# Routing stage: three expert-choice batches instead of two, with rank, weight and slot-table work rescheduled on the tensor, vector and scalar engines

A Trainium2 kernel in raw Bass, reviewed for correctness before it was run.

## The reference

~~~python
import jax, jax.numpy as jnp
from jax import lax
import numpy as np
D_MODEL = 1024
BATCH = 1
SEQ = 1024
DEPTH = 1
DEC_BATCH = 1
DEC_SEQ = 64
PAST_LEN = 1024
CHUNK = 64
NORM_EPS = 1e-6
LOG_FLOOR = 1e-30
HG_HEADS = 4
HG_DK = 128
HG_DV = 128
HG_KW = HG_HEADS * HG_DK
HG_W = HG_HEADS * HG_DV
GLA_HEADS = 4
GLA_DK = 64
GLA_DV = 128
GLA_KW = GLA_HEADS * GLA_DK
GLA_W = GLA_HEADS * GLA_DV
GLA_GATE_RANK = 16
GLA_GATE_NORM = 16.0
IN_SPLITS = (HG_KW, HG_KW, HG_W, HG_W, GLA_KW, GLA_KW, GLA_W, GLA_W, GLA_GATE_RANK, D_MODEL, D_MODEL)
IN_COLS = sum(IN_SPLITS)
N_GROUPS = 4
EXPERTS_PER_GROUP = 8
N_EXPERTS = N_GROUPS * EXPERTS_PER_GROUP
TOPK_IN_GROUP = 2
D_EXPERT = 512
MOE_BLOCK = 128
kernel_name = 'hybrid_hgrn2_gla_hmoe_stream_step'
def rms_norm(x, g):
    xf = x.astype(jnp.float32)
    y = xf * lax.rsqrt(jnp.mean(xf * xf, axis=-1, keepdims=True) + NORM_EPS)
    return (y * g.astype(jnp.float32)).astype(x.dtype)
def gated_head_norm(o, g, gate):
    o = o.astype(jnp.float32)
    o = o * lax.rsqrt(jnp.mean(o * o, axis=-1, keepdims=True) + NORM_EPS) * g.astype(jnp.float32)
    return o * jax.nn.silu(gate.astype(jnp.float32))
def chunked_gated_linear_attention(q, k, v, log_a, s0):
    B, L, H, dk = q.shape
    dv = v.shape[-1]
    C = min(CHUNK, L)
    n = L // C
    def to_chunks(t):
        return t.astype(jnp.float32).reshape(B, n, C, H, t.shape[-1]).transpose(1, 0, 3, 2, 4)
    causal = jnp.tril(jnp.ones((C, C), dtype=bool))[:, :, None]
    causal_f = causal.astype(jnp.float32)
    def step(S, inp):
        qc, kc, vc, gc = inp
        b = jnp.cumsum(gc, axis=2)
        o_inter = jnp.einsum('bhtk,bhkv->bhtv', qc * jnp.exp(b), S)
        diff = b[:, :, :, None, :] - b[:, :, None, :, :]
        decay = jnp.exp(jnp.where(causal, diff, 0.0)) * causal_f
        scores = jnp.einsum('bhtk,bhsk,bhtsk->bhts', qc, kc, decay)
        o = o_inter + jnp.einsum('bhts,bhsv->bhtv', scores, vc)
        b_last = b[:, :, -1, :]
        S = jnp.exp(b_last)[..., None] * S + jnp.einsum(
            'bhsk,bhsv->bhkv', kc * jnp.exp(b_last[:, :, None, :] - b), vc)
        return S, o
    S, o = lax.scan(step, s0.astype(jnp.float32),
                    (to_chunks(q), to_chunks(k), to_chunks(v), to_chunks(log_a)))
    o = o.transpose(1, 0, 3, 2, 4).reshape(B, L, H, dv)
    return o, S
def token_mixer(h, s_hg, s_gla, lb, w_in, hg_onorm, w_gk2, b_gk, gla_onorm, w_br_a, w_br_b, w_out):
    B, L, _ = h.shape
    split_at = np.cumsum(IN_SPLITS)[:-1].tolist()
    hq, hf, hi, hog, gq, gk, gv, gog, glr, ga, gb = jnp.split(h @ w_in, split_at, axis=-1)
    def heads(t, n_h):
        return t.reshape(B, L, n_h, -1)
    z = heads(hf, HG_HEADS).astype(jnp.float32)
    lbh = lb.reshape(HG_HEADS, HG_DK)
    f = lbh + (1.0 - lbh) * jax.nn.sigmoid(z)
    log_f = jnp.log(jnp.maximum(f, LOG_FLOOR))
    k_hg = (1.0 - lbh) * jax.nn.sigmoid(-z)
    q_hg = jax.nn.silu(heads(hq, HG_HEADS).astype(jnp.float32)) * (HG_DK ** -0.5)
    o_hg, s_hg_new = chunked_gated_linear_attention(q_hg, k_hg, heads(hi, HG_HEADS), log_f, s_hg)
    o_hg = gated_head_norm(o_hg, hg_onorm, heads(hog, HG_HEADS)).reshape(B, L, HG_W).astype(h.dtype)
    log_g = jax.nn.log_sigmoid((glr @ w_gk2 + b_gk).astype(jnp.float32)) / GLA_GATE_NORM
    q_gla = heads(gq, GLA_HEADS).astype(jnp.float32) * (GLA_DK ** -0.5)
    o_gla, s_gla_new = chunked_gated_linear_attention(
        q_gla, heads(gk, GLA_HEADS), heads(gv, GLA_HEADS), heads(log_g, GLA_HEADS), s_gla)
    o_gla = gated_head_norm(o_gla, gla_onorm, heads(gog, GLA_HEADS)).reshape(B, L, GLA_W).astype(h.dtype)
    merged = jax.nn.sigmoid(ga) * (o_hg @ w_br_a) + jax.nn.sigmoid(gb) * (o_gla @ w_br_b)
    return merged @ w_out, s_hg_new.astype(s_hg.dtype), s_gla_new.astype(s_gla.dtype)
def routed_experts(xf, eid, wts, w_gate, w_up, w_down):
    T, D = xf.shape
    A = T * TOPK_IN_GROUP
    flat_e = eid.reshape(A).astype(jnp.int32)
    order = jnp.argsort(flat_e)
    sorted_e = flat_e[order]
    counts = jnp.zeros((N_EXPERTS,), jnp.int32).at[flat_e].add(1)
    starts = jnp.cumsum(counts) - counts
    padded = (counts + MOE_BLOCK - 1) // MOE_BLOCK * MOE_BLOCK
    pad_end = jnp.cumsum(padded)
    pad_start = pad_end - padded
    dest = pad_start[sorted_e] + jnp.arange(A, dtype=jnp.int32) - starts[sorted_e]
    n_blocks = -(-A // MOE_BLOCK) + N_EXPERTS
    buf = jnp.zeros((n_blocks * MOE_BLOCK, D), xf.dtype).at[dest].set(xf[order // TOPK_IN_GROUP])
    block_e = jnp.minimum(
        jnp.searchsorted(pad_end, jnp.arange(n_blocks, dtype=jnp.int32) * MOE_BLOCK, side='right'),
        N_EXPERTS - 1)
    def expert_block(args):
        xb, e = args
        return (jax.nn.silu(xb @ w_gate[e]) * (xb @ w_up[e])) @ w_down[e]
    yb = lax.map(expert_block, (buf.reshape(n_blocks, MOE_BLOCK, D), block_e)).reshape(-1, D)
    y_assign = jnp.zeros((A, D), yb.dtype).at[order].set(yb[dest])
    return jnp.einsum('tkd,tk->td', y_assign.reshape(T, TOPK_IN_GROUP, D), wts.astype(yb.dtype))
def hierarchical_moe(h, w_rg, b_rg, w_re, b_re, w_e_gate, w_e_up, w_e_down):
    B, L, D = h.shape
    xf = h.reshape(B * L, D)
    p_group = jax.nn.softmax((xf @ w_rg + b_rg).astype(jnp.float32), axis=-1)
    gp, gi = lax.top_k(p_group, 1)
    le = (xf @ w_re + b_re).astype(jnp.float32).reshape(-1, N_GROUPS, EXPERTS_PER_GROUP)
    le_sel = jnp.take_along_axis(le, gi[:, :, None], axis=1)[:, 0]
    ve, ie = lax.top_k(jax.nn.softmax(le_sel, axis=-1), TOPK_IN_GROUP)
    wts = gp * ve / jnp.sum(ve, axis=-1, keepdims=True)
    eid = gi * EXPERTS_PER_GROUP + ie
    y = routed_experts(xf, eid, wts, w_e_gate, w_e_up, w_e_down)
    return y.reshape(B, L, D).astype(h.dtype)
def run_trunk(x, c, s_hg_all, s_gla_all, lbs, w_ada, b_ada, norm_mix, norm_ffn, w_in, hg_onorm,
              w_gk2, b_gk, gla_onorm, w_br_a, w_br_b, w_out, w_rg, b_rg, w_re, b_re,
              w_e_gate, w_e_up, w_e_down, norm_final):
    new_hg, new_gla = [], []
    for l in range(DEPTH):
        mod = jax.nn.silu(c) @ w_ada[l] + b_ada[l]
        sh1, sc1, g1, sh2, sc2, g2 = jnp.split(mod[:, None, :], 6, axis=-1)
        h = rms_norm(x, norm_mix[l]) * (1.0 + sc1) + sh1
        m, s_hg, s_gla = token_mixer(h, s_hg_all[l], s_gla_all[l], lbs[l], w_in[l], hg_onorm[l],
                                     w_gk2[l], b_gk[l], gla_onorm[l], w_br_a[l], w_br_b[l], w_out[l])
        x = x + g1 * m
        h = rms_norm(x, norm_ffn[l]) * (1.0 + sc2) + sh2
        x = x + g2 * hierarchical_moe(h, w_rg[l], b_rg[l], w_re[l], b_re[l],
                                      w_e_gate[l], w_e_up[l], w_e_down[l])
        new_hg.append(s_hg)
        new_gla.append(s_gla)
    return rms_norm(x, norm_final), jnp.stack(new_hg), jnp.stack(new_gla)
def setup_inputs(seed: int = 0) -> dict:
    key = jax.random.key(seed)
    ks = jax.random.split(key, 32)
    f32 = jnp.float32
    def nrm(k, shape, scale):
        return jax.random.normal(k, shape, f32) * scale
    D = D_MODEL
    return {
        'x_prompt': nrm(ks[0], (BATCH, SEQ, D), 1.0),
        'x_sample': nrm(ks[1], (DEC_BATCH, DEC_SEQ, D), 1.0),
        'c_prompt': nrm(ks[2], (BATCH, D), 1.0),
        'c_sample': nrm(ks[3], (DEC_BATCH, D), 1.0),
        'state_hgrn': nrm(ks[4], (DEPTH, DEC_BATCH, HG_HEADS, HG_DK, HG_DV), 0.5),
        'state_gla': nrm(ks[5], (DEPTH, DEC_BATCH, GLA_HEADS, GLA_DK, GLA_DV), 2.0),
        'w_ada': nrm(ks[6], (DEPTH, D, 6 * D), 0.5 * D ** -0.5),
        'b_ada': nrm(ks[7], (DEPTH, 6 * D), 0.02),
        'norm_mix': 1.0 + nrm(ks[8], (DEPTH, D), 0.02),
        'norm_ffn': 1.0 + nrm(ks[9], (DEPTH, D), 0.02),
        'w_in': nrm(ks[10], (DEPTH, D, IN_COLS), D ** -0.5),
        'hg_lb': nrm(ks[11], (DEPTH, HG_KW), 0.5),
        'hg_onorm': 1.0 + nrm(ks[12], (DEPTH, HG_DV), 0.02),
        'w_gk2': nrm(ks[13], (DEPTH, GLA_GATE_RANK, GLA_KW), GLA_GATE_RANK ** -0.5),
        'b_gk': nrm(ks[14], (DEPTH, GLA_KW), 0.1),
        'gla_onorm': 1.0 + nrm(ks[15], (DEPTH, GLA_DV), 0.02),
        'w_br_a': nrm(ks[16], (DEPTH, HG_W, D), HG_W ** -0.5),
        'w_br_b': nrm(ks[17], (DEPTH, GLA_W, D), GLA_W ** -0.5),
        'w_out': nrm(ks[18], (DEPTH, D, D), D ** -0.5),
        'w_rg': nrm(ks[19], (DEPTH, D, N_GROUPS), D ** -0.5),
        'b_rg': nrm(ks[20], (DEPTH, N_GROUPS), 0.01),
        'w_re': nrm(ks[21], (DEPTH, D, N_EXPERTS), D ** -0.5),
        'b_re': nrm(ks[22], (DEPTH, N_EXPERTS), 0.01),
        'w_e_gate': nrm(ks[23], (DEPTH, N_EXPERTS, D, D_EXPERT), D ** -0.5),
        'w_e_up': nrm(ks[24], (DEPTH, N_EXPERTS, D, D_EXPERT), D ** -0.5),
        'w_e_down': nrm(ks[25], (DEPTH, N_EXPERTS, D_EXPERT, D), D_EXPERT ** -0.5),
        'norm_final': 1.0 + nrm(ks[26], (D,), 0.02),
    }
def reference(x_prompt, x_sample, c_prompt, c_sample, state_hgrn, state_gla, w_ada, b_ada, norm_mix,
              norm_ffn, w_in, hg_lb, hg_onorm, w_gk2, b_gk, gla_onorm, w_br_a, w_br_b, w_out, w_rg, b_rg,
              w_re, b_re, w_e_gate, w_e_up, w_e_down, norm_final):
    sm = jax.nn.softmax(hg_lb.astype(jnp.float32), axis=0)
    lbs = jnp.clip(jnp.cumsum(sm, axis=0) - sm[0], 0.0, 1.0)
    weights = (w_ada, b_ada, norm_mix, norm_ffn, w_in, hg_onorm, w_gk2, b_gk, gla_onorm, w_br_a, w_br_b,
               w_out, w_rg, b_rg, w_re, b_re, w_e_gate, w_e_up, w_e_down, norm_final)
    bp = x_prompt.shape[0]
    s_hg0 = jnp.zeros((DEPTH, bp, HG_HEADS, HG_DK, HG_DV), x_prompt.dtype)
    s_gla0 = jnp.zeros((DEPTH, bp, GLA_HEADS, GLA_DK, GLA_DV), x_prompt.dtype)
    y_prompt, hg_prompt, gla_prompt = run_trunk(x_prompt, c_prompt, s_hg0, s_gla0, lbs, *weights)
    y_sample, hg_sample, gla_sample = run_trunk(x_sample, c_sample, state_hgrn, state_gla, lbs, *weights)
    return (y_prompt, y_sample, hg_prompt, gla_prompt, hg_sample, gla_sample)
_drawn_inputs = setup_inputs
def setup_inputs(seed=0):
    import zlib
    import numpy as np
    out = dict(_drawn_inputs(seed))
    spreads = {}
    factors = {'state_hgrn': 8.0,
     'norm_ffn': 5.388,
     'hg_onorm': 8.0,
     'gla_onorm': 8.0,
     'b_rg': 8.0,
     'b_re': 8.0,
     'norm_final': 2.776}
    for name, (base, spread) in spreads.items():
        noise = np.random.default_rng([zlib.crc32(name.encode()), seed]).standard_normal(out[name].shape)
        drawn = base * np.exp(spread * noise) if base else spread * noise
        out[name] = __import__('jax').numpy.asarray(drawn.astype(out[name].dtype))
    for name, factor in factors.items():
        out[name] = (out[name] * factor).astype(out[name].dtype)
    return out
~~~

## The kernel before

This version passed the check below.

Parts that the change does not touch are left out, as marked.

~~~python
from contextlib import ExitStack
import numpy as np
import concourse.bass as bass
from concourse import mybir
F32 = mybir.dt.float32
F32R = mybir.dt.float32r
BF16 = mybir.dt.bfloat16
I32 = mybir.dt.int32
U32 = mybir.dt.uint32
ALU = mybir.AluOpType
ACT = mybir.ActivationFunctionType
AX = mybir.AxisListType
P = 128
D = 1024
KD = D // P
T_PROMPT = 1024
T_SAMPLE = 64
T = T_PROMPT + T_SAMPLE
NT = T_PROMPT // P
TILES = [(i * P, P) for i in range(NT)] + [(T_PROMPT, T_SAMPLE)]
COLS = [(0, 364), (364, 364), (728, 360)]
DV = 128
HG_HEADS, HG_DK = 4, 128
GLA_HEADS, GLA_DK, RANK = 4, 64, 16
IN_COLS = 5648
Q_HG, Z_HG, V_HG, G_HG, Q_GLA, K_GLA, V_GLA, G_GLA, LR, GATE_A, GATE_B = (
    0, 512, 1024, 1536, 2048, 2304, 2560, 3072, 3584, 3600, 4624)
EPS = 1e-6
LOG_FLOOR = float(np.log(np.float32(1e-30)))
HALVES = (64, 32, 16, 8, 4, 2, 1)
NL = len(HALVES)
START = 20
MERGED_AT = 229344 - 8 * KD * T
# ... lines 34 to 44 left out
class Stage:
    def __init__(self, nc, name):
        self.nc, self.name, self.ctx, self.sems, self.soft, self.starts = nc, name, ExitStack(), [], [], {}
    def __enter__(self):
        self.ctx.__enter__()
# ... lines 50 to 52 left out
    def sb(self, name, shape, dtype=F32, side="left"):
        self.starts[name] = -(-self.nc.sbuf_base // 32) * 32
        return self.ctx.enter_context(self.nc.sbuf_tensor(f"{self.name}_{name}", shape, dtype, side=side))
    def over(self, name, other, start, shape, dtype=F32):
        return self.nc.alloc_sbuf_tensor_at(f"{self.name}_{name}", shape, dtype, offset=self.starts[other] + start)
    def psum(self, name, shape, dtype=F32):
        return self.ctx.enter_context(self.nc.psum_tensor(f"{self.name}_psum_{name}", shape, dtype))
    def sem(self, name):
        s = self.nc.alloc_semaphore(f"{self.name}_{name}")
        self.sems.append(s)
        return s
    def soft_sem(self, name):
        s = self.nc.alloc_semaphore(f"{self.name}_{name}")
        self.soft.append(s)
        return s
    def block(self):
# ... lines 69 to 71 left out
    def clear(self):
        self.nc.clear_and_free_semaphores(self.sems + self.soft)
        self.nc.all_engine_barrier()
def raise_to_start(sp, stage):
# ... lines 76 to 81 left out
def condition(nc, a, mod_d, h_hi, h_lo, ident):
    AC = 512
    NA = 6 * D // AC
    FIRST = 2 * D // AC
# ... lines 86 to 291 left out
def mixers(nc, a, h, h_hi, h_lo, m_hi, m_lo, merged, ident, mix_d, gate_d, outs, consts):
    UNITS = [("gla", 0), ("gla", 1), ("hg", 0), ("hg", 1), ("hg", 2), ("hg", 3)]
    NU, NC = len(UNITS), len(COLS)
    SUB = [2 if kind == "gla" else 1 for kind, _ in UNITS]
    NS = [(NT + 1) * n for n in SUB]
    HG = [kind == "hg" for kind, _ in UNITS]
    NX = [4 if kind == "gla" else 2 for kind, _ in UNITS]
    AX_ = [2 if kind == "gla" else 1 for kind, _ in UNITS]
    def total(per, u):
        return sum(per[:u])
    N_HG = [total([int(x) for x in HG], u) for u in range(NU + 1)]
    J0, X0, H0, G0 = ([total(per, u) for u in range(NU + 1)] for per in (NS, [NT * n for n in SUB], SUB, NX))
    N_GLA = [u - N_HG[u] for u in range(NU + 1)]
# ... lines 305 to 321 left out
    def filled(u, j):
        groups = filling(u)
        if u + 1 == NU:
            return [g for some in groups[j:j + 1] for g in some]
        now = groups[-(-len(groups) * j // NS[u]):-(-len(groups) * (j + 1) // NS[u])]
        return [g for some in now for g in some]
    order = [((0, name), c) for name in first(0) for c in range(NC)]
    for u_ in range(NU):
        order += [((u_, name), c) for name in middle(u_) for c in range(NC)] + [g for some in filling(u_) for g in some]
    loads = [b for b, c in order if c == 0 and b[1] != "logit"]
    place = {g: i for i, g in enumerate(order)}
    load_no = {b: i for i, b in enumerate(loads)}
    def filled_by(u, name):
        of = u if name[0] == "x" else u + 1
        return next(j for j in range(NS[u]) if ((of, name), NC - 1) in filled(u, j))
    masks, eps = consts["masks"], consts["eps"]
    with Stage(nc, "x") as s:
# ... lines 339 to 386 left out
        NB, LAST, MIX_ROWS = KD // 2, HG_HEADS - 1, [4, 5, 6, 7, 0, 1, 2]
        bank_a, bank_b = [p_sc[:, 0], p_sc[:, 1], p_o[:, 1]], [p_proj[:, 0], p_proj[:, 1], p_o[:, 0]]
        starts = {kind: a[name].rearrange("l b h k v -> (l b h k) v") for kind, name in (("hg", "state_hgrn"), ("gla", "state_gla"))}
        def kept(u, name):
            return (place[(u, name), NC - 1] + 1)
        def out_landed(u, sub):
            return 16 * (sum(1 for n in SUB[:u] if n > sub))
        @block.sync
        def _(sp):
            sp.dma_start(lr_w[:, :, :], w_cols[:, :, LR:LR + RANK]).then_inc(lr_in, 16)
            sp.dma_start(gk2[:, :], a["w_gk2"][0]).then_inc(lr_in, 16)
            sp.dma_start(b_gk[:, :], a["b_gk"].rearrange("l (u p) -> p (l u)", p=P), allow_slow_non_contiguous=True).then_inc(lr_in, 16)
            for n, (u, name) in enumerate(loads):
                col = column(u, name)
                if n >= 2:
                    reach(sp, w_lo_done, n - 1)
                sp.dma_start(w[:, n % 2], w_cols[:, :, col:col + P]).then_inc(w_in[n % 2], 16)
            def branch_weights(i):
                n = len(loads) + i
                sp.wait_ge(w_lo_done, n - 1)
                for half in range(2):
# ... lines 408 to 416 left out
            gate_rows(0)
            sp.wait_ge(proj_done, len(order))
            sp.wait_ge(o_out[0], out_landed(NU - 1, 0))
            for n, row in enumerate(MIX_ROWS):
                sp.dma_start(land[:, row, :], mix_d[row]).then_inc(land_in[n // NB], 16)
            branch_weights(2)
# ... lines 423 to 432 left out
        def _(pool):
# ... lines 434 to 438 left out
            nc.gpsimd.tensor_tensor(lr_lo[:, :, :], lr_w[:, :, :], lr_hi[:, :, :].bitcast(F32), ALU.subtract).then_inc(lr_split, 1)
            for n in range(len(loads)):
                reach(pool, w_in[n % 2], 16 * (n // 2 + 1))
                if n >= 2:
                    reach(pool, proj_done, place[loads[n - 2], NC - 1] + 1)
                nc.gpsimd.tensor_copy(w_hi[:, n % 2], w[:, n % 2]).then_inc(w_hi_done, 1)
            def branch_high(i):
                n = len(loads) + i
                pool.wait_ge(w_in[n % 2], 16 * (len(loads) // 2 + 2 * (i // 2 + 1)))
                if i < 2:
                    pool.wait_ge(proj_done, place[loads[n - 2], NC - 1] + 1)
                else:
                    pool.wait_ge(a_done, (i - 1) * NC)
                nc.gpsimd.tensor_copy(w_hi[:, n % 2], w[:, n % 2]).then_inc(w_hi_done, 1)
            branch_high(0)
            branch_high(1)
            for n, row in enumerate(MIX_ROWS):
                pool.wait_ge(land_in[n // NB], 16 * NB if n < NB else 16 * (len(MIX_ROWS) - NB))
                nc.gpsimd.tensor_copy(h_hi[:, row, :], land[:, row, :]).then_inc(mix_hi_done, 1)
            for i in range(2, KD):
                branch_high(i)
        @block.tensor
        def _(pe):
            def project(u, name, c):
                c0, n = COLS[c]
                e = place[(u, name), c]
                reach(pe, proj_kept, e - 1)
                if name == "logit":
# ... lines 467 to 533 left out
            def branch_product(i, row, c, out, start, stop):
                c0, n = COLS[c]
                slot = (len(loads) + i) % 2
                return split_matmul(nc, out[:, 0:n], (w_hi[:, slot, row, :], w_lo[:, slot, row, :]),
                                    (h_hi[:, row, c0:c0 + n], h_lo[:, row, c0:c0 + n]), start, stop)
            def branch_b(i, c):
                pe.wait_ge(w_lo_done, len(loads) + i + 1)
                if i:
                    pe.wait_ge(b_gated, (i - 1) * NC + c + 1)
                elif c < 2:
                    pe.wait_ge(proj_kept, len(order))
                else:
                    pe.wait_ge(o_kept, J0[NU])
# ... lines 547 to 566 left out
            pe.wait_ge(lr_split, 2)
            for c, (c0, n) in enumerate(COLS):
                if c:
                    reach(pe, lr_kept, c)
# ... lines 571 to 578 left out
            for u in range(NU):
                for n_, name in enumerate(middle(u)):
                    for c in range(NC):
                        project(u, name, c)
# ... lines 583 to 619 left out
        def _(act):
            nc.scalar.preload_act_table_set("natural_log_exp_and_others")
            def keep(u, name, c):
                c0, n = COLS[c]
                e = place[(u, name), c]
                if name[0] == "x" and c == 0:
                    xi = G0[u] + int(name[1])
# ... lines 627 to 740 left out
            def states_out(u):
                kind, i = UNITS[u]
                prompt, sample = outs[kind]
                for dst, slot, last in ((prompt, 0, NT), (sample, 3, NT + 1)):
                    reach(act, state_ready, u * (NT + 1) + last)
                    act.dma_start(dst[i * P:(i + 1) * P, :], state[:, slot, :]).then_inc(state_out, 16)
            for c, (c0, n) in enumerate(COLS):
                reach(act, lr_done, c + 1)
                nc.scalar.activation(lr[:, c0:c0 + n], p_tok[0:RANK, 0:n], ACT.Copy).then_inc(lr_kept, 1)
# ... lines 750 to 756 left out
            for u in range(NU):
                kind, i = UNITS[u]
                two = bool(u) and SUB[u - 1] == 2
                if HG[u]:
                    decay_key(u)
# ... lines 762 to 793 left out
                if u:
                    output_out(u - 1, 0)
                if two:
                    square(u - 1, 1)
                if u:
                    gate_x_out(u - 1, NX[u - 1] - 1)
                gate_x(u, 0)
                rest = middle(u)[2:]
                for n_, name in enumerate(rest):
                    keep(u, name, 0)
                    if n_ == 0:
                        ends(u)
                        if two:
                            rstd_part(u - 1, 1, 0)
                    keep(u, name, 1)
                    if n_ == 0:
                        gate_x_out(u, 0)
                        if two:
                            rstd_part(u - 1, 1, 1)
                    if n_ == 1 and two:
                        output_out(u - 1, 1)
                    if name == "g1":
                        gate_g_exp(u, 0)
                    keep(u, name, 2)
                    if n_ == 0 and two:
                        rstd_part(u - 1, 1, 2)
                        rstd(u - 1, 1)
# ... lines 821 to 851 left out
            square(u, 0)
            for c, (c0, n) in enumerate(COLS):
                act.wait_ge(ms_done, H0[u] * NC + c + 1)
                nc.scalar.activation(t1[:, c0:c0 + n], (p_u if c == 1 else p_tok)[:, 0:n], ACT.Ln, bias=eps[:, :]).then_inc(rstd_ln, 1)
                act.wait_ge(rstd_ln, H0[u] * NC + c + 1)
                nc.scalar.activation(t1[:, c0:c0 + n], t1[:, c0:c0 + n], ACT.Exp, scale=-0.5).then_inc(last_exp, 1)
            for c, (c0, n) in enumerate(COLS):
                act.wait_ge(last_ready, c + 1)
                nc.scalar.activation(h_hi[:, LAST, c0:c0 + n], v[0][:, c0:c0 + n], ACT.Copy).then_inc(last_hi, 1)
            gate_x_out(u, NX[u] - 1)
            states_out(u)
            for i in range(KD):
                for c, (c0, n) in enumerate(COLS):
                    if i + 1 == KD:
                        act.wait_ge(piece_done, i * NC + c + 1)
# ... lines 867 to 872 left out
        def _(dve):
            V = nc.vector
# ... lines 875 to 974 left out
            def next_low():
                nonlocal low_no
                n = low_no
                if n == len(loads) + KD:
                    return
                reach(dve, w_hi_done, n + 1)
# ... lines 981 to 1025 left out
            for u in range(NU):
                two = bool(u) and SUB[u - 1] == 2
                reach(dve, b_done, (NT + 1) * (u + 1))
                reach(dve, sc_done, J0[u])
# ... lines 1030 to 1063 left out
                ends(u)
                if two:
                    output(u - 1, 1)
                next_low()
# ... lines 1068 to 1099 left out
                if u + 1 < NU:
                    decay_sum(u + 1)
            for n in range(NB, len(MIX_ROWS)):
                mix_low(n)
            last_output(0)
# ... lines 1105 to 1108 left out
            last_low(2)
            gate_x(NU - 1, NX[NU - 1] - 1)
            for i in range(KD):
                dve.wait_ge(gate_in[i % 2], 32 * (i // 2 + 1))
                for c in range(NC):
                    gate_b(i, c)
                if i:
                    merged_low(i - 1, 0, T)
                for c in range(NC):
                    gate_a(i, c)
                    if c == 0:
                        next_low()
                    if i + 1 == KD and c:
                        merged_low(i, *COLS[c - 1])
            merged_low(KD - 1, *COLS[NC - 1])
def rstd_newton(V, eng, q, done, n0):
    V.tensor_scalar(q[:, 3:4], q[:, 0:1], EPS, q[:, 2:3], ALU.add, ALU.mult).then_inc(done, 1)
    reach(eng, done, n0 + 1)
    V.tensor_scalar(q[:, 4:5], q[:, 3:4], q[:, 2:3], -0.5, ALU.mult, ALU.mult).then_inc(done, 1)
    reach(eng, done, n0 + 2)
    V.tensor_scalar(q[:, 5:6], q[:, 4:5], 1.5, q[:, 2:3], ALU.add, ALU.mult).then_inc(done, 1)
    reach(eng, done, n0 + 3)
def out_router(nc, a, mod_d, x2_d, h2_d, m_hi, m_lo, ident, consts, route, early):
    NTT = NT + 1
    eid, pos, wts, m_all = route["eid"], route["pos"], route["wts"], route["m_all"]
    with Stage(nc, "o") as s:
        w = s.sb("w", [P, 4, D])
        w_hi, w_lo = s.sb("w_hi", [P, KD, D], F32R), s.sb("w_lo", [P, KD, D], F32R)
        rows = s.sb("rows", [P, 2, 3, D])
        x, x2, h2 = s.sb("x", [P, 2, D]), s.sb("x2", [P, 2, D]), s.sb("h2", [P, 2, D])
        hT = s.sb("hT", [P, KD, P])
        stat = s.sb("stat", [P, 2, 8])
        w_r, b_r = s.sb("w_r", [P, KD, 36]), s.sb("b_r", [P, 36])
        m_tile, m_before = s.sb("m_tile", [P, NTT, NE], BF16), s.sb("m_before", [P, NE], BF16)
        tri_b, ones_b = s.sb("tri_b", [P, P], BF16), s.sb("ones_b", [P, P], BF16)
        p_m, p_h = s.psum("m", [P, 2, D]), s.psum("h", [P, KD, P])
        at, digits = s.sb("at", [P, 2, 2, P], BF16), s.sb("digits", [P, 2, 2, 2, NE], BF16)
        BATCHES = [(0, 6), (6, NTT)]
        p_l, p_r = s.psum("l", [P, 512]), s.psum("r", [P, 512])
        at_ready, table_done, tri_in = s.sem("at_ready"), s.sem("table_done"), s.sem("tri_in")
        w_in = [s.sem(f"w_in{i}") for i in range(4)]
        x_in, x2_out, h2_out = ([s.sem(f"{name}{i}") for i in range(2)] for name in ("x_in", "x2_out", "h2_out"))
        w_hi_done, w_lo_done = s.sem("w_hi_done"), s.sem("w_lo_done")
        rows_in, rows_scaled, small_in, ready = s.sem("rows_in"), s.sem("rows_scaled"), s.sem("small_in"), s.sem("ready")
        m_done, m_gated, x2_ready, sumsq, rstd_act, rstd_dve = (
            s.sem("m_done"), s.sem("m_gated"), s.sem("x2_ready"), s.sem("sumsq"), s.sem("rstd_act"), s.sem("rstd_dve"))
        h2_scaled, h2_ready, h2_turned, hT_ready, logits_done = (
            s.sem("h2_scaled"), s.sem("h2_ready"), s.sem("h2_turned"), s.sem("hT_ready"), s.sem("logits_done"))
        routed, gap_ready, gap_exp, diff_ready, ratio_ready = (
            s.sem("routed"), s.sem("gap_ready"), s.sem("gap_exp"), s.sem("diff_ready"), s.sem("ratio_ready"))
        logits_kept, hot_ready, rank_done = s.sem("logits_kept"), s.sem("hot_ready"), s.sem("rank_done")
        block = s.block()
        w_out = a["w_out"].rearrange("l (k p) c -> p (l k) c", p=P)
        spare, used = w[:, :, :].rearrange("p a c -> p (a c)"), 0
        def scratch(*shape):
            nonlocal used
            used += int(np.prod(shape))
            names = "abc"[:len(shape)]
            return spare[:, used - int(np.prod(shape)):used].rearrange(
                f"p ({' '.join(names)}) -> p {' '.join(names)}", **dict(zip(names[1:], shape[1:])))
        lg, tsum, counted = scratch(NTT, 36), scratch(2, NE), scratch(NE)
        gmax, gsum, group, best, first, second, ratio, den, g8 = (scratch(NTT, 1) for _ in range(9))
        gap, cand_g, one_g = (scratch(NTT, 4) for _ in range(3))
        picked = scratch(NTT * 4, 8).rearrange("p (t g) e -> p t g e", g=4)
        sel, below, cand, one_e = (scratch(NTT, 8) for _ in range(4))
        hot = scratch(NTT * 2, NE).rearrange("p (t k) e -> p t k e", k=2)
        ranked = scratch(NTT * 2, NE).rearrange("p (t k) e -> p t k e", k=2)
        def x_rows(t):
            t0, n = TILES[t]
            return (a["x_prompt"][0, t0:t0 + n, :] if t < NT else a["x_sample"][0]), n
        @block.sync
        def _(sp):
            sp.dma_start(h2[:, 0, 0:P], a["shapes"][:, NMASK + P + 4 * (NT + 1):]).then_inc(tri_in, 16)
            for k in range(KD):
                if k >= 4:
                    reach(sp, w_lo_done, k - 3)
                sp.dma_start(w[:, k % 4, :], w_out[:, k, :]).then_inc(w_in[k % 4], 16)
            for g in range(2):
                for i, part in enumerate((2, 4, 3)):
                    sp.dma_start(rows[:, g, i, :], mod_d[g:g + 1, part * D:(part + 1) * D].partition_broadcast(P)).then_inc(rows_in, 16)
            sp.dma_start(x2[:, 0, :], a["norm_ffn"].partition_broadcast(P)).then_inc(rows_in, 16)
# ... lines 1190 to 1219 left out
        def _(pool):
            nc.gpsimd.memset(m_before[:, :], 0.0).then_inc(ready, 1)
            nc.gpsimd.memset(ones_b[:, :], 1.0).then_inc(ready, 1)
            pool.wait_ge(tri_in, 16)
# ... lines 1224 to 1227 left out
        @block.scalar
        def _(act):
            nc.scalar.preload_act_table_set("natural_log_exp_and_others")
            for k in range(KD):
                reach(act, w_in[k % 4], 16 * (k // 4 + 1))
                nc.scalar.activation(w_hi[:, k, :], w[:, k % 4, :], ACT.Copy).then_inc(w_hi_done, 1)
            def statistic(t):
                n = TILES[t][1]
                q = stat[0:n, t % 2]
                reach(act, x2_ready, t + 1)
                if t == 0:
                    act.wait_ge(ready, 6)
                if t >= 2:
                    reach(act, h2_ready, t - 1)
                    reach(act, h2_turned, t - 1)
                    reach(act, h2_out[t % 2], 16 * (t // 2))
                nc.scalar.activation(h2[0:n, t % 2, :], x2[0:n, t % 2, :], ACT.Square, scale=float(D) ** -0.5,
                                     accum_out=q[:, 0:1]).then_inc(sumsq, 1)
                reach(act, sumsq, t + 1)
                nc.scalar.activation(q[:, 1:2], q[:, 0:1], ACT.Ln, bias=consts["eps"][0:n, :]).then_inc(rstd_act, 1)
                reach(act, rstd_act, 2 * t + 1)
                nc.scalar.activation(q[:, 2:3], q[:, 1:2], ACT.Exp, scale=-0.5).then_inc(rstd_act, 1)
            def keep_turned(t):
                n = TILES[t][1]
                reach(act, h2_turned, t + 1)
                if t:
                    reach(act, logits_done, t)
                nc.scalar.activation(hT[:, :, 0:n], p_h[:, :, 0:n], ACT.Copy).then_inc(hT_ready, 1)
            def soft(b):
                ta, tb = BATCHES[b]
                reach(act, gap_ready, b + 1)
                nc.scalar.activation(gap[:, ta:tb], gap[:, ta:tb], ACT.Exp).then_inc(gap_exp, 1)
                reach(act, diff_ready, b + 1)
                nc.scalar.activation(ratio[:, ta:tb], second[:, ta:tb], ACT.Exp).then_inc(ratio_ready, 1)
            for t in range(NTT):
                statistic(t)
                keep_turned(t)
                if t == BATCHES[0][1]:
                    soft(0)
            soft(1)
        @block.vector
        def _(dve):
            V = nc.vector
            steps = 0
            def step(ins):
                nonlocal steps
                ins.then_inc(routed, 1)
                steps += 1
                reach(dve, routed, steps)
            def residual(t):
                n, g = TILES[t][1], int(t == NT)
                reach(dve, m_done, t + 1)
                if t >= 2:
                    reach(dve, x2_out[t % 2], 16 * (t // 2))
                V.tensor_tensor(x2[0:n, t % 2, :], p_m[0:n, t % 2, :], rows[0:n, g, 0, :], ALU.mult).then_inc(m_gated, 1)
                reach(dve, m_gated, t + 1)
                reach(dve, x_in[t % 2], 16 * (t // 2 + 1))
                V.tensor_tensor(x2[0:n, t % 2, :], x2[0:n, t % 2, :], x[0:n, t % 2, :], ALU.add).then_inc(x2_ready, 1)
            def norm(t):
                n, g = TILES[t][1], int(t == NT)
                q = stat[0:n, t % 2]
                reach(dve, rstd_act, 2 * t + 2)
                rstd_newton(V, dve, q, rstd_dve, 3 * t)
                V.scalar_tensor_tensor(out=h2[0:n, t % 2, :], in0=x2[0:n, t % 2, :], scalar=q[:, 5:6], in1=rows[0:n, g, 1, :],
                                       op0=ALU.mult, op1=ALU.mult).then_inc(h2_scaled, 1)
                reach(dve, h2_scaled, t + 1)
                V.tensor_tensor(h2[0:n, t % 2, :], h2[0:n, t % 2, :], rows[0:n, g, 2, :], ALU.add).then_inc(h2_ready, 1)
            def keep_logits(t):
                n = TILES[t][1]
                reach(dve, logits_done, t + 1)
                V.tensor_tensor(lg[0:n, t, :], p_l[0:n, 0:36], b_r[0:n, :], ALU.add).then_inc(logits_kept, 1)
            def choose(b):
                ta, tb = BATCHES[b]
                m = tb - ta
                count = consts["count"]
                def of(x):
                    return x[:, ta:tb]
# ... lines 1305 to 1336 left out
                V.tensor_tensor(of(m_tile), of(hot)[:, :, 0, :], of(hot)[:, :, 1, :], ALU.add).then_inc(hot_ready, 1)
            def weigh(b):
                ta, tb = BATCHES[b]
                m = tb - ta
                reach(dve, gap_exp, b + 1)
                step(V.tensor_reduce(gsum[:, ta:tb], gap[:, ta:tb], AX.X, ALU.add))
                reach(dve, ratio_ready, b + 1)
                step(V.scalar_tensor_tensor(out=den[:, ta:tb], in0=ratio[:, ta:tb], scalar=1.0, in1=gsum[:, ta:tb],
                                            op0=ALU.add, op1=ALU.mult))
                step(V.reciprocal(wts[:, ta:tb, 0:1], den[:, ta:tb]))
                step(V.tensor_tensor(wts[:, ta:tb, 1:2], wts[:, ta:tb, 0:1], ratio[:, ta:tb], ALU.mult))
                reach(dve, rank_done, b + 1)
                ranks = p_r[:, 0:NTT * NE].rearrange("p (t e) -> p t e", e=NE)[:, ta:tb]
                step(V.tensor_tensor(ranked[:, ta:tb], hot[:, ta:tb], ranks.unsqueeze(2).broadcast_to([P, m, 2, NE]), ALU.mult))
                step(V.tensor_reduce(pos[:, ta:tb, :], ranked[:, ta:tb], AX.X, ALU.add))
            def count_tiles(out, tb):
                step(V.tensor_reduce(counted, m_tile[:, 0:tb, :].rearrange("p t e -> p e t"), AX.X, ALU.add))
                step(V.tensor_copy(out, counted))
            def place(t):
                n = TILES[t][1]
                if t >= 2:
                    reach(dve, table_done, t - 1)
                for k in range(2):
                    V.tensor_scalar(at[0:n, t % 2, k, :], consts["slots"][0:n, :], pos[0:n, t, k:k + 1], None, ALU.is_equal)
                V.tensor_tensor(digits[0:n, t % 2], hot[0:n, t].unsqueeze(2).broadcast_to([n, 2, 2, NE]),
                                consts["digits"][0:n, t].unsqueeze(3).broadcast_to([n, 2, 2, NE]), ALU.mult).then_inc(at_ready, 1)
            def add_table(b):
                placed = p_r[:, 384:384 + 2 * NE].rearrange("p (a e) -> p a e", e=NE)
                reach(dve, table_done, BATCHES[b][1])
                if b:
                    step(V.tensor_tensor(tsum[:, :, :], tsum[:, :, :], placed, ALU.add))
                else:
                    step(V.tensor_copy(tsum[:, :, :], placed))
            for k in range(KD):
                reach(dve, w_hi_done, k + 1)
                V.tensor_tensor(w_lo[:, k, :], w[:, k % 4, :], w_hi[:, k, :].bitcast(F32), ALU.subtract).then_inc(w_lo_done, 1)
            dve.wait_ge(rows_in, 112)
            for g in range(2):
                V.scalar_tensor_tensor(out=rows[:, g, 1, :], in0=rows[:, g, 1, :], scalar=1.0, in1=x2[:, 0, :],
                                       op0=ALU.add, op1=ALU.mult).then_inc(rows_scaled, 1)
            dve.wait_ge(rows_scaled, 2)
            dve.wait_ge(small_in, 64)
            dve.wait_ge(ready, 6)
            first_end = BATCHES[0][1]
            for t in range(NTT):
                residual(t)
                norm(t)
                if t:
                    keep_logits(t - 1)
                if t == first_end:
                    choose(0)
                if t == first_end + 1:
                    weigh(0)
                    for i in range(first_end):
                        place(i)
                    add_table(0)
            keep_logits(NT)
            count_tiles(m_before[:, :], first_end)
            choose(1)
            weigh(1)
            for i in range(first_end, NTT):
                place(i)
            step(V.memset(m_tile[TILES[NT][1]:P, NT, :], 0.0))
            count_tiles(m_all[:, :], NTT)
            add_table(1)
            step(V.scalar_tensor_tensor(out=tsum[:, 0, :], in0=tsum[:, 0, :], scalar=64.0, in1=tsum[:, 1, :],
                                        op0=ALU.mult, op1=ALU.add))
            step(V.tensor_scalar(tsum[:, 1, :], tsum[:, 0, :], -1.0, float(EMPTY), ALU.mult, ALU.add))
            step(V.tensor_copy(route["tbl"][:, :], tsum[:, 1, :]))
            step(V.tensor_scalar(route["src"][:, :], route["tbl"][:, :], 1, None, ALU.logical_shift_right))
        @block.tensor
        def _(pe):
            def project(t, half):
                t0, n = TILES[t]
                c = 512 * half
                if t >= 2 and half == 0:
                    reach(pe, m_gated, t - 1)
                for k in range(KD):
                    if t == 0 and c == 0:
                        reach(pe, w_lo_done, k + 1)
                    m = split_matmul(nc, p_m[0:n, t % 2, c:c + 512], (m_hi[:, k, t0:t0 + n], m_lo[:, k, t0:t0 + n]),
                                     (w_hi[:, k, c:c + 512], w_lo[:, k, c:c + 512]), k == 0, k == KD - 1)
                if half:
                    m.then_inc(m_done, 1)
            def turn(t):
                n = TILES[t][1]
                reach(pe, h2_ready, t + 1)
                if t:
                    reach(pe, hT_ready, t)
                for k in range(KD):
                    m = nc.tensor.transpose(p_h[:, k, 0:n], h2[0:n, t % 2, k * P:(k + 1) * P], ident[0:n, 0:n])
                m.then_inc(h2_turned, 1)
            def logits(t):
                n = TILES[t][1]
                reach(pe, hT_ready, t + 1)
                if t:
                    reach(pe, logits_kept, t)
                else:
                    pe.wait_ge(small_in, 64)
                for k in range(KD):
                    m = nc.tensor.matmul(p_l[0:n, 0:36], hT[:, k, 0:n], w_r[:, k, :], start=(k == 0), stop=(k == KD - 1))
                m.then_inc(logits_done, 1)
            def rank(b):
                ta, tb = BATCHES[b]
                reach(pe, hot_ready, b + 1)
                if b == 0:
                    pe.wait_ge(ready, 6)
                else:
                    reach(pe, table_done, ta)
                for t in range(ta, tb):
                    n = TILES[t][1]
                    out = p_r[:, t * NE:(t + 1) * NE]
                    m = nc.tensor.matmul(out, tri_b[0:n, :], m_tile[0:n, t, :], start=True, stop=(t == 0))
                    if ta:
                        m = nc.tensor.matmul(out, ones_b[:, :], m_before[:, :], start=False, stop=(t == ta))
                    for i in range(ta, t):
                        m = nc.tensor.matmul(out, ones_b[:, :], m_tile[:, i, :], start=False, stop=(i == t - 1))
                m.then_inc(rank_done, 1)
            def table(t, b):
                n = TILES[t][1]
                ta, tb = BATCHES[b]
                reach(pe, at_ready, t + 1)
                for k in range(2):
                    m = nc.tensor.matmul(p_r[:, 384:384 + 2 * NE], at[0:n, t % 2, k, :], digits[0:n, t % 2, k].rearrange("p a e -> p (a e)"),
                                         start=(t == ta and k == 0), stop=(t == tb - 1 and k == 1))
                m.then_inc(table_done, 1)
            for t in range(2):
                for half in range(2):
                    project(t, half)
            for t in range(NTT):
                turn(t)
                if t + 2 < NTT:
                    project(t + 2, 0)
                logits(t)
                if t + 2 < NTT:
                    project(t + 2, 1)
                if t == BATCHES[0][1]:
                    rank(0)
                if t == BATCHES[0][1] + 1:
                    for i in range(BATCHES[0][1]):
                        table(i, 0)
            rank(1)
            for i in range(BATCHES[0][1], NTT):
                table(i, 1)
NE = 32
F = 512
CAP = 128
RING = 8
NOVER = 2 * T // (CAP + 1)
NSLOT = NE * CAP + NOVER * P
EMPTY = 8192
def weight_order():
    order = []
    for e in range(NE):
        order += [("g", e), ("u", e)] + ([("d", e - 1)] if e else [])
    return [(part, e, half) for part, e in order + [("d", NE - 1)] for half in range(2)]
def half_rows(part, half):
    n = KD // 2 if part != "d" else F // P // 2
    return slice(half * n, (half + 1) * n)
def weight_view(a, part, e, half):
    name = {"g": "w_e_gate", "u": "w_e_up", "d": "w_e_down"}[part]
    return a[name][0][e].rearrange("(k p) f -> p k f", p=P)[:, half_rows(part, half), :]
def weight_rows(ap, part):
    return ap.rearrange("p (k f) -> p k f", k=KD // 2 if part != "d" else F // P // 2)
def experts(nc, a, mod_d, x2_d, outs, consts, route, table_d, h2_d, y_d, ident, early):
    N, KF, HALF = CAP, F // P, 512
    order = weight_order()
    place = {m: i for i, m in enumerate(order)}
    with Stage(nc, "e") as s:
        w, w_in = early["w"], early["w_in"]
        tbl, src = route["tbl"], route["src"]
        g_hi, g_lo = s.sb("g_hi", [P, KD, F], F32R), s.sb("g_lo", [P, KD, F], F32R)
        u_hi, u_lo = s.sb("u_hi", [P, KD, F], F32R), s.sb("u_lo", [P, KD, F], F32R)
        d_hi, d_lo = s.sb("d_hi", [P, KF, D], F32R), s.sb("d_lo", [P, KF, D], F32R)
        xg, y = s.sb("xg", [N, 2, D]), s.sb("y", [N, 2, D])
        x_hi, x_lo = s.sb("x_hi", [P, KD, N], F32R), s.sb("x_lo", [P, KD, N], F32R)
        hid = s.sb("hid", [N, F])
        hid_hi, hid_lo = s.sb("hid_hi", [P, KF, N], F32R), s.sb("hid_lo", [P, KF, N], F32R)
        p_x, p_y = s.psum("x", [P, KD, N]), s.psum("y", [P, D])
        p_g, p_u, p_h = s.psum("g", [P, F]), s.psum("u", [P, F]), s.psum("h", [P, KF, N])
        p_c = s.psum("c", [P, 512])
        NTT = NT + 1
        NK = 2 * NTT
# ... lines 1520 to 1543 left out
        FIRST, COUNT = NE * CAP, NOVER
# ... lines 1545 to 1558 left out
        v.held = v.sem("held")
        s.soft += v.sems + v.soft
        GROUPS = [(0, 3), (3, 6), (6, 8), (8, NTT)]
        g2, nf, x3 = early["g2"], early["nf"], early["x2"]
# ... lines 1563 to 1576 left out
        def staged(part, e, half):
            return weight_rows(w[place[part, e, half] % RING], part)
        @block.sync
        def _(sp):
            for i, (part, e, half) in enumerate(order):
                if i < RING:
                    continue
# ... lines 1584 to 1693 left out
        def _(act):
            nc.scalar.preload_act_table_set("natural_log_exp_and_others")
            def high(part, e):
                for half in range(2):
                    i = place[part, e, half]
                    reach(act, w_in[i % RING], 16 * (i // RING + 1))
                    if e and half == 0:
# ... lines 1701 to 1776 left out
            for t in range(NTT):
                if t + 2 < NTT:
                    scale_y(t + 2)
                square(t)
                for i, (_, tb) in enumerate(GROUPS):
                    if t + 1 == tb:
                        root(i)
        @block.vector
        def _(dve):
            V = nc.vector
# ... lines 1787 to 1894 left out
            done = 0
            for i, (ta, tb) in enumerate(GROUPS):
                for t in range(done, min(tb + 1, NTT)):
                    mixed(t)
# ... lines 1899 to 1979 left out
INPUTS = ["x_prompt", "x_sample", "c_prompt", "c_sample", "state_hgrn", "state_gla", "w_ada", "b_ada", "norm_mix",
# ... lines 1981 to 1992 left out
NMASK = NL * 64
def program(nc, a, outs, scratch):
    with Stage(nc, "all") as s:
# ... lines 1996 to 2003 left out
        NTT = NT + 1
# ... lines 2005 to 2030 left out
        with Stage(nc, "mg") as m:
# ... lines 2032 to 2039 left out
            early.update(x2=[x2_rows[:, t, :] for t in range(NT)] + [rest[:, 0, :]], x2_rows=x2_rows, g2=rest[:, 1:3, :], nf=rest[:, 3, :])
            experts(nc, a, scratch["mod"], scratch["x2"], outs, consts, route, scratch["table"], scratch["h2"], scratch["y"], ident, early)
            m.clear()
OUTPUTS = [(1, T_PROMPT, D), (1, T_SAMPLE, D), (1, 1, HG_HEADS, HG_DK, DV), (1, 1, GLA_HEADS, GLA_DK, DV),
           (1, 1, HG_HEADS, HG_DK, DV), (1, 1, GLA_HEADS, GLA_DK, DV)]
SCRATCH = {"mod": ((2, 6 * D), F32), "mix": ((8, P, T), F32), "gate": ((16, P, T), F32), "x2": ((T, D), F32), "h2": ((T, D), F32),
           "y": ((2 * T, D), F32), "table": ((NSLOT, 1), I32)}
def kernel(**inputs):
    import concourse.bacc as bacc
# ... lines 2049 to 2051 left out
    for name, x in [(n, inputs[n]) for n in INPUTS] + [("shapes", shape_constants())]:
        x = np.ascontiguousarray(x)
        arrays[f"in_{name}"] = x
        a[name] = nc.dram_tensor(f"in_{name}", x.shape, mybir.dt.from_np(x.dtype), kind="ExternalInput").ap()
    outs = [nc.dram_tensor(f"out_{i}", shape, F32, kind="ExternalOutput").ap() for i, shape in enumerate(OUTPUTS)]
    scratch = {n: nc.dram_tensor(f"scratch_{n}", shape, dtype).ap() for n, (shape, dtype) in SCRATCH.items()}
    program(nc, a, outs, scratch)
    r = run(nc, [arrays], core_ids=[0])
    return tuple(r.results[0][f"out_{i}"] for i in range(len(OUTPUTS)))
~~~

## The change

The router handles the nine token tiles in batches so that top-k choice, ranking and slot-table work can hide under the output projection. The change splits the tiles into three batches, (0, 4), (4, 7) and (7, 9), so that less routing work is left after the last tile. The running expert counts in `m_before` are refreshed after each batch but the last. The last batch's ranking is issued among the second batch's table matmuls, so that the tensor engine works while the vector engine finishes its choices.

~~~diff
--- before.py
+++ after.py
@@ -1142,9 +1142,9 @@
         m_tile, m_before = s.sb("m_tile", [P, NTT, NE], BF16), s.sb("m_before", [P, NE], BF16)
         tri_b, ones_b = s.sb("tri_b", [P, P], BF16), s.sb("ones_b", [P, P], BF16)
         p_m, p_h = s.psum("m", [P, 2, D]), s.psum("h", [P, KD, P])
         at, digits = s.sb("at", [P, 2, 2, P], BF16), s.sb("digits", [P, 2, 2, 2, NE], BF16)
-        BATCHES = [(0, 6), (6, NTT)]
+        BATCHES = [(0, 4), (4, 7), (7, NTT)]
         p_l, p_r = s.psum("l", [P, 512]), s.psum("r", [P, 512])
         at_ready, table_done, tri_in = s.sem("at_ready"), s.sem("table_done"), s.sem("tri_in")
         w_in = [s.sem(f"w_in{i}") for i in range(4)]
         x_in, x2_out, h2_out = ([s.sem(f"{name}{i}") for i in range(2)] for name in ("x_in", "x2_out", "h2_out"))
@@ -1261,11 +1261,12 @@
                 nc.scalar.activation(ratio[:, ta:tb], second[:, ta:tb], ACT.Exp).then_inc(ratio_ready, 1)
             for t in range(NTT):
                 statistic(t)
                 keep_turned(t)
-                if t == BATCHES[0][1]:
-                    soft(0)
-            soft(1)
+                for b, (_, tb) in enumerate(BATCHES):
+                    if t == tb:
+                        soft(b)
+            soft(len(BATCHES) - 1)
         @block.vector
         def _(dve):
             V = nc.vector
             steps = 0
@@ -1376,30 +1377,39 @@
                                        op0=ALU.add, op1=ALU.mult).then_inc(rows_scaled, 1)
             dve.wait_ge(rows_scaled, 2)
             dve.wait_ge(small_in, 64)
             dve.wait_ge(ready, 6)
-            first_end = BATCHES[0][1]
+            (_, one), (_, two), _ = BATCHES
             for t in range(NTT):
                 residual(t)
                 norm(t)
                 if t:
                     keep_logits(t - 1)
-                if t == first_end:
+                if t == one:
                     choose(0)
-                if t == first_end + 1:
+                if t == one + 1:
                     weigh(0)
-                    for i in range(first_end):
+                    count_tiles(m_before[:, :], one)
+                    for i in range(one):
                         place(i)
                     add_table(0)
+                if t == two:
+                    choose(1)
+                if t == two + 1:
+                    weigh(1)
+                    count_tiles(m_before[:, :], two)
+                    for i in range(one, two - 1):
+                        place(i)
             keep_logits(NT)
-            count_tiles(m_before[:, :], first_end)
-            choose(1)
-            weigh(1)
-            for i in range(first_end, NTT):
-                place(i)
+            choose(2)
             step(V.memset(m_tile[TILES[NT][1]:P, NT, :], 0.0))
             count_tiles(m_all[:, :], NTT)
+            place(two - 1)
+            weigh(2)
             add_table(1)
+            for i in range(two, NTT):
+                place(i)
+            add_table(2)
             step(V.scalar_tensor_tensor(out=tsum[:, 0, :], in0=tsum[:, 0, :], scalar=64.0, in1=tsum[:, 1, :],
                                         op0=ALU.mult, op1=ALU.add))
             step(V.tensor_scalar(tsum[:, 1, :], tsum[:, 0, :], -1.0, float(EMPTY), ALU.mult, ALU.add))
             step(V.tensor_copy(route["tbl"][:, :], tsum[:, 1, :]))
@@ -1474,11 +1484,16 @@
                     rank(0)
                 if t == BATCHES[0][1] + 1:
                     for i in range(BATCHES[0][1]):
                         table(i, 0)
-            rank(1)
-            for i in range(BATCHES[0][1], NTT):
+                if t == BATCHES[1][1]:
+                    rank(1)
+            for i in range(*BATCHES[1]):
+                if i == BATCHES[1][1] - 1:
+                    rank(2)
                 table(i, 1)
+            for i in range(*BATCHES[2]):
+                table(i, 2)
 NE = 32
 F = 512
 CAP = 128
 RING = 8
~~~

## The check

The check is the build for the chip, then a run in the instruction-level simulator with its race detector on. The run must end, and the outputs must be finite and agree with the reference within bounds. The ways it can end:

A. it passes
B. a data race: two accesses to the same memory (SBUF, PSUM or DRAM) that nothing orders, a PSUM bank conflict among them
C. a semaphore race: a wait that different increments can meet, or an increment or clear that is not ordered with a wait and can change what the wait sees
D. deadlock or hang: instructions wait on each other for ever, whether the build finds the cycle, the simulator stops, or the run times out
E. NaN or inf turns up in an output or on the way
F. wrong values: finite, but they differ from the reference by more than the check allows
G. a read of memory that was never written or still holds another tile's data, or an access out of bounds
H. the build refuses the kernel: no space, an operand or instruction that the hardware rules do not allow, or a check of the builder such as low-precision accumulation
I. the chip stops the program with an error

## The review, before the run

NT = 8 and NTT = 9. The bodies of `reach` and of most of `choose` are not shown. Every visible use of `reach` reads as a wait for at least n.

**Scalar engine.** `soft(0)` runs at t = 4 and `soft(1)` at t = 7. The bound 9 is never met inside the loop, so `soft(len(BATCHES) - 1)` runs `soft(2)` once. That gives three `gap_exp` and three `ratio_ready` increments against waits for 1, 2 and 3. `statistic(5)` and `statistic(8)` wait behind `soft(0)` and `soft(1)`, which need only `choose(0)` at t = 4 and `choose(1)` at t = 7. Safe.

**First batch.**
- PE `rank(0)` at t = 4 needs `hot_ready` 1 from `choose(0)`.
- `weigh(0)` at t = 5 needs `rank_done` 1.
- `table(0..3, 0)` need `at_ready` 1 to 4.
- `place(2)` and `place(3)` need `table_done` 1 and 2, and `add_table(0)` needs 4.
- `logits_kept` 5, which PE wants at t = 5, is posted before `weigh(0)`.

No cycle here.

**`m_before`.** The t = 5 write precedes `choose(1)`, whose `hot_ready` releases `rank(1)`. The t = 8 rewrite follows the `rank_done` 2 wait in `weigh(1)`. Both are ordered.

**`at` and `digits`.** `place(4)`, `place(5)` and `place(6)` wait for `table_done` 3, 4 and 5, so each slot is free. `place(6)` uses `pos` from `weigh(1)`. Safe.

**`m_tile` memset.** It touches partitions 64 to 127 of tile 8, while `rank(2)` reads `m_tile[0:n, t, :]` with n = 64. Disjoint.

**`p_r` up to t = 8.** `weigh(0)`, `add_table(0)` and `weigh(1)` each read the bank before the vector engine posts the `at_ready` or `hot_ready` that releases the next PE write. Safe.

**Least trusted place: `rank(2)` between `table(5, 1)` and `table(6, 1)`.** The unchanged `rank` contains, for b > 0, `reach(pe, table_done, ta)`.
- For b = 1, ta = 4. Four tables were issued at t = 5, so the wait is met.
- For b = 2, ta = 7. The new loop calls `rank(2)` at `i == BATCHES[1][1] - 1`, which is i = 6, before that trip's `table(i, 1)`.

The only increment of `table_done` is the `m.then_inc(table_done, 1)` at the end of `table`, on PE itself. By then `table(0..3, 0)`, `table(4, 1)` and `table(5, 1)` have been issued, so the count is at most 6. PE waits for 7. The seventh increment comes from `table(6, 1)`, which is behind this wait in the same in-order stream.

The vector engine cannot help. It passes `choose(2)`, the memset, `count_tiles` and `place(6)` (which needs only 5). `weigh(2)` then stops at `reach(dve, rank_done, b + 1)`, which needs 3 while the count is 2. PE waits on itself and the vector engine waits on PE, so the kernel never leaves this stage. In the old code `rank(1)` waited for 6 after exactly six tables, which is why the same line was harmless.

**Behind that wait.** Two more faults would appear if the wait were merely lowered to 6.
- `rank(2)` issues matmuls with `start=True` into the bank where the batch-1 table group (columns 384 to 447) is still open. The Trainium skill's PSUM page says that such a start clears the written bits of the whole 2 KiB bank in the quadrants it writes. `table(6, 1)`, with start false, would then overwrite the sums of tiles 4 and 5.
- `place(6)` is posted before `weigh(2)`, so `table(6, 1)` could write `p_r` while `weigh(2)` reads ranks from it. The same page calls this a bank collision.

Neither is reached, because PE stops first.

**Other classes.** Tile shapes, dtypes and allocations do not change, so a build refusal or an out-of-bounds access is unlikely. No new NaN source appears in the shown code.

Chances: A 2%, B 4%, C 1%, D 88%, E 0.5%, F 3%, G 0.5%, H 0.5%, I 0.5%.

Forecast: D

## The result

The version failed with a data race.

~~~text
RaceCondition: Single-core race (core 0)
WRITE(o_m_tile) without proper synchronization with prior op WRITE(o_m_tile) which is DVE instruction #1096, but this WRITE is only synchronized with DVE instructions through #1095.
Prior Instruction I-10831 : DVE TensorTensor wait:S[o_routed]>=80 out=[dt.bfloat16@o_m_tile_set+224:[[288, 128], [1, 64]]] in=[dt.float32@o_w_set+1633:[[4096, 128], [64, 2], [1, 32]], dt.float32@o_w_set+1665:[[4096, 128], [64, 2], [1, 32]]] op=AluOpType.add  update:S[o_hot_ready]++1
Current Instruction I-10832 : DVE Memset out=[dt.uint32@o_m_tile_set+9344:[[144, 64], [1, 16]]] mode=Const constant=0  update:S[o_routed]++1
~~~

## The repair

A later version passed the same check. Against the failing version:

~~~diff
--- before.py
+++ after.py
@@ -1394,22 +1394,23 @@
                     add_table(0)
                 if t == two:
                     choose(1)
                 if t == two + 1:
                     weigh(1)
                     count_tiles(m_before[:, :], two)
                     for i in range(one, two - 1):
                         place(i)
             keep_logits(NT)
+            place(two - 1)
             choose(2)
+            reach(dve, hot_ready, len(BATCHES))
             step(V.memset(m_tile[TILES[NT][1]:P, NT, :], 0.0))
             count_tiles(m_all[:, :], NTT)
-            place(two - 1)
             weigh(2)
             add_table(1)
             for i in range(two, NTT):
                 place(i)
             add_table(2)
             step(V.scalar_tensor_tensor(out=tsum[:, 0, :], in0=tsum[:, 0, :], scalar=64.0, in1=tsum[:, 1, :],
                                         op0=ALU.mult, op1=ALU.add))
             step(V.tensor_scalar(tsum[:, 1, :], tsum[:, 0, :], -1.0, float(EMPTY), ALU.mult, ALU.add))
             step(V.tensor_copy(route["tbl"][:, :], tsum[:, 1, :]))
@@ -1482,21 +1483,20 @@
                     project(t + 2, 1)
                 if t == BATCHES[0][1]:
                     rank(0)
                 if t == BATCHES[0][1] + 1:
                     for i in range(BATCHES[0][1]):
                         table(i, 0)
                 if t == BATCHES[1][1]:
                     rank(1)
             for i in range(*BATCHES[1]):
-                if i == BATCHES[1][1] - 1:
-                    rank(2)
                 table(i, 1)
+            rank(2)
             for i in range(*BATCHES[2]):
                 table(i, 2)
 NE = 32
 F = 512
 CAP = 128
 RING = 8
 NOVER = 2 * T // (CAP + 1)
 NSLOT = NE * CAP + NOVER * P
 EMPTY = 8192
~~~

## Which parts matter

Each of these was run through the same check:

- only the part of the repair at lines 1403 to 1406 (from `choose(2)`) of the failing version: deadlocked ("DeadlockException: Deadlock detected! / simulate(): machine quiescent with 29 timeline(s) still parked — deadlock: /   core 0 I-10854: parked on SemWait { wait: SyncWait { sync_type: semaphore, id: 147, ant_name: Some("o_rank_done"), wait_mode: sem_ge_imm, wait_value: Some(3), wait_reg: None }, receive_overhead_ns: 7 }")
- only the part of the repair at lines 1491 to 1494 (from `if i == BATCHES[1][1] - 1:`) of the failing version: failed with a data race, as before

## Why

**The fault.** The new tail of the vector stream has these two lines next to each other:

`choose(2)`
`step(V.memset(m_tile[TILES[NT][1]:P, NT, :], 0.0))`

The last instruction of `choose` is `V.tensor_tensor(of(m_tile), of(hot)[:, :, 0, :], of(hot)[:, :, 1, :], ALU.add).then_inc(hot_ready, 1)`. Here `of(x)` returns `x[:, ta:tb]`, so for batch (7, 9) it writes tiles 7 and 8 on all 128 partitions. The memset writes tile 8 on partitions 64 to 127. The two overlap there.

The tool's addresses agree.
- The first write starts at element 224 = 7 × 32 and covers 64 elements on 128 partitions.
- The memset is in uint32 words with 144 words per partition. Offset 9344 = 64 × 144 + 128, which is partition 64, word 128, or bf16 element 256 = 8 × 32. It covers 16 words, or 32 elements, on 64 partitions.

Nothing orders the pair. `step` posts `routed` and waits for it, but the add posts `hot_ready` instead. The add itself waits for `S[o_routed]>=80`, so the vector engine has waited for everything through #1095 and never for the add, #1096. The `step` around the memset waits only after the memset.

**Why it was safe before.** In the passing version `weigh(1)` stood between `choose(1)`, then the last batch, and the memset. It contains `reach(dve, rank_done, b + 1)`. PE's `rank(1)` posts that only after `reach(pe, hot_ready, b + 1)`, so the add had finished. The change put `weigh(2)` after the memset and lost that order.

**The repair.** `reach(dve, hot_ready, len(BATCHES))` waits for the third `hot_ready`, which the add of `choose(2)` posts on completion. It is a real order between the two writes, so it cures the race.

The partial runs separate two faults.
- With only the vector-engine hunk the race is gone and the kernel deadlocks, with 29 timelines parked, the printed one on `o_rank_done` at 3.
- With only the tensor-engine hunk it fails with a data race, as before.

**The second fault.** In PE's code order `rank(2)` stands at i = 6, before `table(6, 1)`. Inside it, `reach(pe, table_done, ta)` waits for 7. Only six tables precede it (0 to 3, then 4 and 5), and the seventh increment belongs to `table(6, 1)`, later in the same stream. PE therefore waits for itself. The vector engine, in `weigh(2)`, waits for `rank_done` 3, which `rank(2)` posts behind that wait.

Moving `rank(2)` after the loop puts all seven tables first. That cures the deadlock and does nothing for the race. Both hunks are needed.

**Not settled.** Moving `place(two - 1)` was not run apart from the `reach`. By the code it does not order the two writes: `choose(2)` would still be next to the memset. In either position it precedes the `rank_done` wait in `weigh(2)`, so it does not bear on the deadlock either. The deadlock text names the vector engine's wait by its semaphore, but PE's parked instruction is not printed and is read from the code.

## On a chip

The race alone may do no harm: by the model on the Trainium skill's VectorE page, an instruction whose output starts in a different quadrant from the last output to that memory is held until earlier Vector instructions finish, and the memset starts at partition 64 after a write starting at 0. That page calls this a model, and nothing shown measures this pair; if the add did land late, the choices of unused rows would be counted into `m_all`. The deadlock in the same version rests on semaphore counts in the code and would hang a chip too.

## The review in hindsight

The review chose D. The deadlock it traced is real, and the run with only the vector-engine hunk shows it, but it is the second fault.

The step that stopped short is "**`m_tile` memset.** It touches partitions 64 to 127 of tile 8, while `rank(2)` reads `m_tile[0:n, t, :]` with n = 64. Disjoint." What it says of the PE reader is right, but it compared the memset with that reader only. It never compared it with the write just before it on the same engine, and so left the order of those two writes unchecked.

The add at the end of `choose` was printed, with all partitions in its output and `.then_inc(hot_ready, 1)` where other lines use `step`. The diff also showed `weigh` moving from before the memset to after it.

The review then wrote that the vector engine "passes `choose(2)`, the memset, `count_tiles` and `place(6)`" before it stops. That sentence already put the memset earlier than the hang, so an unordered access there would be reported first.

Its remarks on two hazards in `p_r` if the wait were lowered to 6 were not run.

## What to carry to other kernels

When a change moves an instruction past a block that contained waits, list what those waits ordered, including pairs on one engine. In code with a helper such as `step`, look for instructions that post a different semaphore: off the tensor engine, the next instruction of the same engine that overlaps their output needs a wait, direct or through another engine, or an explicit drain before it, that orders it after them. When a deadlock has been found, still check every access that each engine makes before it stops, because a race there can be reported first, as it was here. A wait for n increments must stand after n increments in program order if the waiting engine posts them itself.
